# Two-layer modulated block with causal attention, gated matrix memory and spatial gating

A Trainium2 kernel in raw Bass, and a series of changes to it. Each change is traced through the code, then its result is given.

SP streams halves of the weight matrices through three slots of raw in the order of STREAM, with one semaphore raw_in per slot. ACT copies each half other than those of ada_w into w_hi, DVE subtracts that copy to form w_lo, and activations are split in the same way into act_hi and act_lo. PE multiplies into four acc banks and four work banks of PSUM, and ACT and DVE move the results to SBUF with the activation functions, norms and gates. Pool and ACT load the small parameters, and Pool builds identities, masks and selectors. Each engine runs its own program in the Block, and only explicit semaphore counts order the engines, the DMAs and the reuse of aliased buffers.

## The inputs

The reference program's inputs, by name, type and shape:

~~~text
x: float32 [1, 512, 1024]
c: float32 [1, 1024]
ln_g: float32 [2, 1024]
ada_w: float32 [2, 1024, 3072]
ada_b: float32 [2, 3072]
w_in: float32 [2, 1024, 3072]
w_out: float32 [2, 1024, 1024]
a_q_g: float32 [1, 64]
a_k_g: float32 [1, 64]
b_conv_w: float32 [1, 4, 512]
b_conv_b: float32 [1, 512]
b_wq: float32 [1, 128, 4, 4]
b_wk: float32 [1, 128, 4, 4]
b_wv: float32 [1, 128, 4, 4]
b_w_gates: float32 [1, 1536, 8]
b_b_gates: float32 [1, 8]
b_out_g: float32 [1, 512]
b_skip: float32 [1, 512]
c_ln_g: float32 [1, 1024]
c_ln_b: float32 [1, 1024]
c_ws: float32 [1, 8, 128, 128]
c_bs: float32 [1, 8, 128]
~~~

## The kernel

This version passes the check below. Parts that the changes do not touch are left out, as marked.

~~~python
from contextlib import ExitStack
import concourse.bass as bass
from concourse import mybir
F32 = mybir.dt.float32
F32R = mybir.dt.float32r
BF16 = mybir.dt.bfloat16
ALU = mybir.AluOpType
ACT = mybir.ActivationFunctionType
AX_X = mybir.AxisListType.X
P = 128
D = 1024
T = 512
KT = D // P
NT = T // P
CH = 512
KH = 4
AH = 8
DA = 64
MH = 4
VP = 130
NEG = -1e30
RAW = 3
SPLIT = 2
LNEXP = "natural_log_exp_and_others"
CHUNKS = [
# ... lines 26 to 34 left out
HALVES = [(c, kh) for c in range(len(CHUNKS)) for kh in CHUNKS[c][3]]
NHALF = len(HALVES)
ADA_FIRST = [(0, 2), (0, 3), (0, 0), (0, 1)]
ADA_LATER = [(0, 4), (0, 5), (1, 2), (1, 3), (1, 0), (1, 1), (1, 4), (1, 5)]
ADA = ADA_FIRST + ADA_LATER
GATE_ITEMS = [n for n, (_, cc) in enumerate(ADA) if cc >= 4]
MOD_ITEMS = [n for n, (_, cc) in enumerate(ADA) if cc < 4]
ADA_SLOT = {n: (2 * (n - 4), 1) for n in range(4, 12)} | {10: (13, 0), 11: (14, 1)}
ADA_USE_SLOT = {n: (s, g + 1) for n, (s, g) in ADA_SLOT.items()} | {10: (16, 2), 11: (17, 2)}
def plan_stream():
    stream = [("ada", n) for n in range(2 * len(ADA_FIRST))]
    ada = 2 * len(ADA_FIRST)
    for w in range(NHALF):
        stream.append(("w", w))
        if w % 2 == 1 and ada < 2 * len(ADA):
            stream += [("ada", ada), ("ada", ada + 1)]
            ada += 2
    return stream
STREAM = plan_stream()
PLACE = {item: n for n, item in enumerate(STREAM)}
ROWS = {}
for _name, _rows in (("ada_b", 48), ("ln_g", 16), ("c", 8), ("conv_w", 16), ("conv_b", 4), ("out_g", 4),
                     ("skip", 4), ("c_ln_g", 8), ("q_g", 1), ("k_g", 1)):
    ROWS[_name] = (sum(r for _, r in ROWS.values()), _rows)
NROWS = sum(r for _, r in ROWS.values())
UNITS = [(2 * p + e, i, e) for p in range(AH // 2) for i in range(NT) for e in range(2)]
NU = len(UNITS)
S_ORDER = (0, 1, 3, 2)
PAD = 256
def PT_ON_ACT(u):
    return UNITS[u][1] == 3
LAG = 2
ATT_SLOTS = {}
# ... lines 68 to 71 left out
YA_SPLIT = {8 * p + 11: p for p in range(3)} | {NU + LAG: 3}
Y_ORDER = (4, 5, 6, 7, 0, 1, 2, 3)
ATT_SLOTS[(12, 2)] = list(range(ATT_SLOTS[(12, 2)][0], NU + LAG + 1))
def build(nc, x, c, ln_g, ada_w, ada_b, w_in, w_out, a_q_g, a_k_g, b_conv_w, b_conv_b, b_wq, b_wk, b_wv,
          b_w_gates, b_b_gates, b_out_g, b_skip, c_ln_g, c_ln_b, c_ws, c_bs, out):
    with ExitStack() as ctx:
        def sb(name, shape, dt=F32):
            return ctx.enter_context(nc.sbuf_tensor(name, shape, dt))
        def sem(name):
            return ctx.enter_context(nc.semaphore(name))
        acc = [ctx.enter_context(nc.psum_tensor(f"acc{g}", [P, 512], F32)) for g in range(4)]
        work = [ctx.enter_context(nc.psum_tensor(f"work{g}", [P, 512], F32)) for g in range(4)]
# ... lines 84 to 137 left out
        bs_bc = gate_bc[:, :].rearrange("p (g t) -> p g t", g=8)
        expw = probs[:, :, :].rearrange("p a b -> p (a b)")
        xn = xc[:, :, :].rearrange("p (a b) t -> p a (b t)", a=2)
        gates_t = conv[:, 3, :]
        run = conv[0:4, 0:3, :].rearrange("p a t -> p (a t)").rearrange("p (b n) -> p b n", b=2)
        rows = probs[:, 2, 0:P]
        block_diag = wts[:, 512:640].rearrange("p (b o) -> p b o", o=4)
        wqkv = wts[:, 640:688].rearrange("p (m h o) -> p m h o", m=3, h=4)
        wg_pad = num[:, :, :].rearrange("p a b -> p (a b)")[:, 1040:1424].rearrange("p (b r) -> p b r", r=32)
        tmp = conv
        OFF = [0, 512, 896, 1152]
        def col(name, n, k=1):
            r = ROWS[name][0] + n
            return cols[:, r:r + k]
        raw_in = [sem(f"raw_in{s}") for s in range(RAW)]
        ada_used = sem("ada_used")
        w_hi_ready, w_lo_ready = sem("w_hi_ready"), sem("w_lo_ready")
        even_half_done, acc_ready = sem("even_half_done"), sem("acc_ready")
        acc_freed_act, acc_freed_dve = sem("acc_freed_act"), sem("acc_freed_dve")
        rows_in, x_in, small_in, ws_in, wg_in = (sem("rows_in"), [sem(f"x_in{t}") for t in range(NT)],
                                                 sem("small_in"), sem("ws_in"), sem("wg_in"))
        consts, pool_step, dve_step, act_step = sem("consts"), sem("pool_step"), sem("dve_step"), sem("act_step")
        wg_zero, pool_prep = sem("wg_zero"), sem("pool_prep")
        rows_t, cols_ready, c_ready = sem("rows_t"), sem("cols_ready"), sem("c_ready")
        ss_ready, ln_ready, xn_ready = sem("ss_ready"), sem("ln_ready"), sem("xn_ready")
        var_ready = sem("var_ready")
        xt_psum, xt_evac = sem("xt_psum"), sem("xt_evac")
        wm_psum, wm_evac, sg_psum0, sg_ready = sem("wm_psum"), sem("wm_evac"), sem("sg_psum0"), sem("sg_ready")
        ada_evac, modc_psum, mod_ready = sem("ada_evac"), sem("modc_psum"), sem("mod_ready")
        gate_b_in, gate_psum, gate_ready = sem("gate_b_in"), sem("gate_psum"), sem("gate_ready")
        h_exact, h_hi, h_ready = sem("h_exact"), sem("h_hi"), sem("h_ready")
        conv_step, xc_ready = sem("conv_step"), sem("xc_ready")
        wvt_psum, wvt_ready, eff_psum, eff_ready = (sem("wvt_psum"), sem("wvt_ready"), sem("eff_psum"),
                                                    sem("eff_ready"))
        mv_psum, mv_evac, mqk_psum, mqk_evac = sem("mv_psum"), sem("mv_evac"), sem("mqk_psum"), sem("mqk_evac")
        skip_done = sem("skip_done")
        g_psum, g_evac, gt_psum, gt_abs, gt_ln, lf_ready = (sem("g_psum"), sem("g_evac"), sem("gt_psum"),
                                                            sem("gt_abs"), sem("gt_ln"), sem("lf_ready"))
        cum_psum, a_ready, at_psum, m_rows, mc_psum, mc_ready, guard_ready = (
            sem("cum_psum"), sem("a_ready"), sem("at_psum"), sem("m_rows"), sem("mc_psum"), sem("mc_ready"),
            sem("guard_ready"))
        mb_psum, mexp, st_psum, wt_mult, wt_ready, pv_psum, num_evac = (
            sem("mb_psum"), sem("mexp"), sem("st_psum"), sem("wt_mult"), sem("wt_ready"), sem("pv_psum"),
            sem("num_evac"))
        hb_ready, hbt_psum, yb_part = sem("hb_ready"), sem("hbt_psum"), sem("yb_part")
        q_evac, k_evac, qk_ss, qk_ln, k_norm = (sem("q_evac"), sem("k_evac"), sem("qk_ss"),
                                                        sem("qk_ln"), sem("k_norm"))
        sq_used = sem("sq_used")
        qt_zero, qt_psum, kt_psum, qt_ready, kt_ready = (sem("qt_zero"), sem("qt_psum"), sem("kt_psum"),
                                                         sem("qt_ready"), sem("kt_ready"))
        s_psum, bias_ready, exp_ready, p_ready, pt_psum, pt_dve, pt_act, o_psum = (
            sem("s_psum"), sem("bias_ready"), sem("exp_ready"), sem("p_ready"), sem("pt_psum"), sem("pt_dve"),
# ... lines 190 to 207 left out
        def landed(eng, item):
            n = PLACE[item]
            eng.wait_ge(raw_in[n % RAW], 16 * (n // RAW + 1))
            return n % RAW
        def half_done(eng, w):
            if w % 2:
                eng.wait_ge(acc_ready, 4 * (w // 2) + 4)
            else:
                eng.wait_ge(even_half_done, w // 2 + 1)
        DVE_CHUNKS = [n for n, ch in enumerate(CHUNKS) if ch[5] in ("y0", "y1")]
        def acc_free(eng, chunk, g):
            before = sum(n < chunk for n in DVE_CHUNKS)
            if chunk in DVE_CHUNKS:
                eng.wait_ge(acc_freed_dve, 4 * before + g + 1)
            else:
                eng.wait_ge(acc_freed_act, 4 * (chunk - before) + g + 1)
        def what(w):
            return CHUNKS[HALVES[w][0]][5]
        block = ctx.enter_context(nc.Block())
        @block.sync
        def _(sp):
            for n, (kind, m) in enumerate(STREAM):
                if n >= RAW:
                    before = STREAM[n - RAW]
                    if before[0] == "ada":
                        sp.wait_ge(ada_used, before[1] + 1)
                    else:
                        sp.wait_ge(w_lo_ready, before[1] + 1)
                if kind == "ada":
                    layer, cc = ADA[m // 2]
                    src = ada_views[layer][:, KH * (m % 2):KH * (m % 2) + KH, CH * cc:CH * cc + CH]
                else:
                    chunk, kh = HALVES[m]
                    mat, layer, cc = CHUNKS[chunk][:3]
                    src = w_views[mat][layer][:, KH * kh:KH * kh + KH, CH * cc:CH * cc + CH]
                    if m == 15:
                        sp.wait_ge(s_psum, NU)
                        for t in range(NT):
                            sp.dma_start(xres[:, t, :], x_view[:, t, :]).then_inc(x_in[t], 16)
                sp.dma_start(raw[:, n % RAW, :, :], src).then_inc(raw_in[n % RAW], 16)
            for cc in range(2):
                for t in range(NT):
                    sp.wait_ge(out_ready, 4 * cc + t + 1)
                    sp.dma_start(out_view[:, t, CH * cc:CH * cc + CH],
                                 xres[:, t, CH * cc:CH * cc + CH]).then_inc(stored, 16)
            sp.wait_ge(stored, 16 * 8)
        @block.gpsimd
        def _(pool):
            count = [0]
            def link(ins):
                count[0] += 1
                ins.then_inc(pool_step, 1)
                pool.wait_ge(pool_step, count[0])
            link(pool.memset(wg_pad, 0.0))
            pool.dma_start(wg_pad[:, :, 0:8], b_w_gates[0].rearrange("(b p) r -> p b r", p=P)).then_inc(wg_in, 16)
            pool.dma_start(ws_raw, c_ws[0].rearrange("g t s -> t g s")).then_inc(ws_in, 16)
            pool.dma_start(lnb_bc, c_ln_b[0:1, :].to_broadcast((P, D))).then_inc(small_in, 16)
            pool.dma_start(gate_bc[:, :], c_bs[0:1].rearrange("a g t -> a (g t)").to_broadcast((P, D))).then_inc(small_in, 16)
            pool.dma_start(bg_bc[:, :], b_b_gates[0:1, :].to_broadcast((P, 8))).then_inc(small_in, 16)
            for m, w in enumerate((b_wq, b_wk, b_wv)):
                pool.dma_start(wqkv[:, m, :, :],
                               w[0].rearrange("(h b) i o -> (b i) h o", h=4)).then_inc(small_in, 16)
            link(pool.memset(ident[:], 0.0))
            pool.affine_select(out=ident[:], in_=ident[:], compare_op=ALU.not_equal, fill=1.0, base=0,
                               pattern=[[-1, P]], channel_multiplier=1).then_inc(consts, 1)
            link(pool.memset(c_pad[:], 0.0))
            pool.memset(ones[:], 1.0).then_inc(consts, 1)
            link(pool.memset(ident_bf[:], 0.0))
            pool.affine_select(out=ident_bf[:], in_=ident_bf[:], compare_op=ALU.not_equal, fill=1.0, base=0,
                               pattern=[[-1, P]], channel_multiplier=1).then_inc(consts, 1)
            link(pool.memset(causal_bf[:], 0.0))
            pool.affine_select(out=causal_bf[:], in_=causal_bf[:], compare_op=ALU.is_ge, fill=NEG, base=0,
                               pattern=[[-1, P]], channel_multiplier=1).then_inc(consts, 1)
            link(pool.memset(upper[:], 1.0))
            pool.affine_select(out=upper[:], in_=upper[:], compare_op=ALU.is_ge, fill=0.0, base=0,
                               pattern=[[1, P]], channel_multiplier=-1).then_inc(consts, 1)
            pool.wait_ge(ws_in, 16)
            pool.affine_select(out=ws_raw, in_=ws_raw, compare_op=ALU.is_ge, fill=0.0, base=0,
                               pattern=[[0, 8], [-1, P]], channel_multiplier=1).then_inc(pool_prep, 1)
            link(pool.memset(block_diag, 1.0))
            link(pool.affine_select(out=block_diag, in_=block_diag, compare_op=ALU.is_ge, fill=0.0, base=0,
# ... lines 289 to 302 left out
            pool.affine_select(out=head_sel[:], in_=head_sel[:], compare_op=ALU.not_equal, fill=1.0, base=0,
                               pattern=[[-1, MH], [0, P]], channel_multiplier=1).then_inc(pool_prep, 1)
            link(pool.memset(gate_sel[:], 0.0))
            for g in range(4):
                link(pool.affine_select(out=gate_sel[:], in_=gate_sel[:], compare_op=ALU.not_equal, fill=1.0,
                                        base=-32 * g, pattern=[[-1, 8]], channel_multiplier=1))
            pool.wait_ge(sg_psum0, 8)
            pool.memset(mvals[:, :, :, P:P + 1], 1.0).then_inc(pool_prep, 1)
            pool.memset(neg_m[:], 0.0).then_inc(pool_prep, 1)
            def gate_bias(n):
                layer, cc = ADA[n]
                pool.wait_ge(ada_evac, n + 1)
                if n > GATE_ITEMS[0]:
                    pool.wait_ge(gate_b_in, 16 * GATE_ITEMS.index(n))
                pool.dma_start(ada_row[1:2, n % 2, :], ada_b[layer:layer + 1, CH * cc:CH * cc + CH]).then_inc(gate_b_in, 16)
            gate_bias(4)
            gate_bias(5)
            pool.wait_ge(xc_ready, MH)
            pool.memset(run[:, :, 0:PAD], 0.0).then_inc(pool_prep, 1)
            for h in range(MH):
                for n, s in enumerate(S_ORDER):
                    pool.wait_ge(wt_mult, NT * h + n + 1)
                    blk = wts[:, OFF[s]:OFF[s] + P]
                    pool.affine_select(out=blk, in_=blk, compare_op=ALU.is_ge, fill=0.0, base=0,
                                       pattern=[[1, P]], channel_multiplier=-1).then_inc(wt_ready, 1)
            pool.wait_ge(st_psum, 4 * MH)
            pool.wait_ge(wt_ready, NT * MH)
            for e in range(2):
                if e:
                    pool.wait_ge(qt_zero, 1)
                pool.memset(xres[64 - 64 * e:P - 64 * e, :, CH * e:CH * e + CH], 0.0).then_inc(qt_zero, 1)
            gate_bias(10)
            gate_bias(11)
        @block.tensor
        def _(pe):
            def group(w, g):
# ... lines 339 to 377 left out
            def mod_cols(n, bank):
                pe.wait_ge(ada_evac, n + 1)
                for q in range(4):
                    last = pe.matmul(bank[:, q:q + 1], ada_row[:, n % 2, P * q:P * q + P], ones[:, 0:1],
                                     start=True, stop=True)
                last.then_inc(modc_psum, 1)
            def gate_row(n, bank):
                pe.wait_ge(ada_evac, n + 1)
                pe.wait_ge(gate_b_in, 16 * (GATE_ITEMS.index(n) + 1))
                pe.matmul(bank[:, :], ones[:, :], ada_row[:, n % 2, :], start=True, stop=True).then_inc(gate_psum, 1)
            pe.wait_ge(rows_in, 16 * 12)
            pe.wait_ge(consts, 2)
            pe.transpose(work[0][:, 0:NROWS], rows[0:NROWS, :], ident[0:NROWS, 0:NROWS]).then_inc(rows_t, 1)
            for t in range(NT):
                pe.wait_ge(xn_ready, t + 1)
                for hf in range(2):
                    n = 2 * t + hf
                    if n >= 4:
                        pe.wait_ge(xt_evac, n - 3)
# ... lines 397 to 400 left out
            pe.wait_ge(pool_prep, 1)
            pe.wait_ge(cols_ready, 1)
            for hf in range(2):
                for q in range(4):
# ... lines 405 to 407 left out
            for g in range(8):
                pe.wait_ge(wm_evac, g // 4 + 1)
                pe.matmul(work[g // 4][:, P * (g % 4):P * (g % 4) + P], lnb_bc[:, P * g:P * g + P], wm[:, g, :],
                          start=True, stop=True).then_inc(sg_psum0, 1)
            pe.wait_ge(c_ready, 1)
            for n in range(4):
                if n >= 1:
# ... lines 415 to 417 left out
            def wv_transposes():
                pe.wait_ge(consts, 5)
                pe.wait_ge(pool_prep, 2)
                pe.wait_ge(sg_ready, 2)
                for h in range(4):
                    last = pe.transpose(work[0][:, P * h:P * h + P], wbd[:, 2, h, :], ident[:, :])
                last.then_inc(wvt_psum, 1)
            def gate_eff():
                pe.wait_ge(wvt_ready, 1)
                pe.wait_ge(wg_in, 16)
                for h in range(4):
                    last = pe.matmul(work[1][:, 8 * h:8 * h + 8], wvt[:, h, :], wg_pad[:, 8 + h, 0:8],
                                     start=True, stop=True)
                last.then_inc(eff_psum, 1)
            def m_values(t):
                if t == 0:
                    pe.wait_ge(acc_freed_act, MH)
                    pe.wait_ge(eff_ready, 1)
                if t == 3:
                    pe.wait_ge(mv_evac, 1)
                for h in range(MH):
                    last = pe.matmul(work[t % 3][:, P * h:P * h + P], bx[:, h, 3 + P * t:3 + P * t + P],
                                     wbd[:, 2, h, :], start=True, stop=True)
                last.then_inc(mv_psum, 1)
            def m_qk(n):
                pe.wait_ge(mv_evac, 4)
                pe.wait_ge(xc_ready, n % 4 + 1)
                pe.wait_ge(pool_prep, 4)
                if n >= 3:
# ... lines 447 to 464 left out
            def cumulate():
                pe.wait_ge(lf_ready, 1)
                pe.matmul(work[2][:, 0:16], upper[:, :], gt[:, 4, :], start=True, stop=False)
                pe.matmul(work[2][:, 0:16], ones[:, :], pre[:, :, :].rearrange("p t h -> p (t h)"), start=False,
                          stop=True).then_inc(cum_psum, 1)
            def a_rows():
                pe.wait_ge(a_ready, 1)
                for t in range(NT):
                    last = pe.transpose(work[0][0:4, P * t:P * t + P], gt[:, 6, 4 * t:4 * t + 4], ident[:, :])
                last.then_inc(at_psum, 1)
            def m_cols():
                pe.wait_ge(m_rows, 1)
                for t in range(NT):
                    last = pe.transpose(work[1][:, 4 * t:4 * t + 4], neg_m[0:4, P * t:P * t + P], ident[0:4, 0:4])
                last.then_inc(mc_psum, 1)
            def m_scores(h):
# ... lines 481 to 486 left out
                for s, bank, at in ((0, 1, 0), (1, 2, 0), (3, 2, 384)):
                    n = T - P * s
                    pe.matmul(work[bank][:, at:at + n], mk[:, h, P * s:P * s + P], mq[:, h, P * s:T],
                              start=True, stop=True).then_inc(st_psum, 1)
            def m_scores2(h):
                pe.wait_ge(mexp, NT * (h + 1))
                pe.matmul(work[0][:, 0:256], mk[:, h, 256:384], mq[:, h, 256:T], start=True,
                          stop=True).then_inc(st_psum, 1)
            def m_values_out(h):
                pe.wait_ge(wt_ready, NT * (h + 1))
                for t in range(NT):
                    bank = work[1 + t // 2]
# ... lines 499 to 514 left out
            def qk_transposes(n):
                if n == 0:
                    pe.wait_ge(q_evac, 4)
                    pe.wait_ge(num_evac, 2 * MH)
                if n == 4:
                    pe.wait_ge(k_norm, 4)
                if 2 <= n < 6:
                    pe.wait_ge(qt_ready, n - 1)
# ... lines 523 to 529 left out
            def a_scores(u):
                h, i, e = UNITS[u]
                if u < 2:
                    pe.wait_ge(qt_ready, 4)
                    pe.wait_ge(kt_ready, 4)
                    pe.wait_ge(qt_zero, 2)
                else:
                    pe.wait_ge(exp_ready, u - 1)
# ... lines 538 to 564 left out
            def pt_done(eng, u):
                n = sum(PT_ON_ACT(v) for v in range(u + 1))
                if PT_ON_ACT(u):
                    eng.wait_ge(pt_act, n)
                else:
                    eng.wait_ge(pt_dve, u + 1 - n)
# ... lines 571 to 594 left out
            def at(slot, job):
                extra.setdefault(slot, []).append(job)
# ... lines 597 to 622 left out
            def ada_later(n):
                pe.wait_ge(*bank3_free[n])
                ada_pair(n, work[3])
# ... lines 626 to 644 left out
        def _(act_e):
            count = [0]
            def link(ins):
                count[0] += 1
                ins.then_inc(act_step, 1)
                act_e.wait_ge(act_step, count[0])
            def copy(dst, src):
                return nc.scalar.activation(dst, src, ACT.Copy)
            def rsqrt(y, v, ready, n, done):
                act_e.wait_ge(ready, n)
                link(nc.scalar.activation(y, v, ACT.Ln))
                nc.scalar.activation(y, y, ACT.Exp, scale=-0.5).then_inc(done, 1)
            def split_hi(w):
                s = landed(act_e, ("w", w))
                if w >= SPLIT:
                    half_done(act_e, w - SPLIT)
                copy(w_hi[:, w % SPLIT, :, :], raw[:, s, :, :]).then_inc(w_hi_ready, 1)
            def ada_out(n):
                act_e.wait_ge(ada_used, 2 * n + 2)
                copy(ada_row[:, n % 2, :], work[3][:, :]).then_inc(ada_evac, 1)
            flat = [("ada_b", ada_b), ("ln_g", ln_g), ("c", c)]
            for name, a in flat:
                r, n = ROWS[name]
                act_e.dma_start(rows[r:r + n, :], a.rearrange("l (j f) -> (l j) f", f=P)).then_inc(rows_in, 16)
            for name, a in (("conv_w", b_conv_w[0]), ("conv_b", b_conv_b), ("out_g", b_out_g), ("skip", b_skip),
                            ("c_ln_g", c_ln_g)):
                r, n = ROWS[name]
                act_e.dma_start(rows[r:r + n, :], a.rearrange("l (j f) -> (l j) f", f=P)).then_inc(rows_in, 16)
            for name, a in (("q_g", a_q_g), ("k_g", a_k_g)):
                r = ROWS[name][0]
                for e in range(2):
                    act_e.dma_start(rows[r:r + 1, DA * e:DA * e + DA], a).then_inc(rows_in, 16)
            for t in range(NT):
                act_e.dma_start(xres[:, t, :], x_view[:, t, :]).then_inc(x_in[t], 16)
            nc.scalar.preload_act_table_set("silu_and_others")
            for t in range(NT):
                act_e.wait_ge(x_in[t], 16)
                nc.scalar.activation(act[:, 2 * t:2 * t + 2, :].rearrange("p a b -> p (a b)"), xres[:, t, :], ACT.Square,
                                     accum_out=rms[:, 0, t:t + 1]).then_inc(ss_ready, 1)
            act_e.wait_ge(cols_ready, 1)
            act_e.wait_ge(consts, 2)
            nc.scalar.activation(c_pad[:, :, 0], col("c", 0, 8), ACT.Silu).then_inc(c_ready, 1)
            nc.scalar.preload_act_table_set(LNEXP)
            rsqrt(rms[:, 2, 0:4], rms[:, 1, 0:4], var_ready, 1, ln_ready)
            for n in range(8):
                act_e.wait_ge(xt_psum, n + 1)
                t, hf = n // 2, n % 2
                copy(act[:, 4 * hf:4 * hf + 4, P * t:P * t + P],
                     acc[n % 4][:, :].rearrange("p (k q) -> p k q", k=4)).then_inc(xt_evac, 1)
            for hf in range(2):
                act_e.wait_ge(wm_psum, hf + 1)
                copy(wm[:, 4 * hf:4 * hf + 4, :], work[hf][:, :].rearrange("p (k q) -> p k q", k=4)).then_inc(wm_evac, 1)
            for n in range(4):
                ada_out(n)
            split_hi(0)
            for k in range(KT):
                act_e.wait_ge(h_exact, k + 1)
                copy(act_hi[:, k, :], act[:, k, :]).then_inc(h_hi, 1)
            todo = {}
            def at(slot, job):
                todo.setdefault(slot, []).append(job)
            def acc_wait(w, g):
                act_e.wait_ge(acc_ready, 4 * (w // 2) + g + 1)
            def bx_out(g):
                acc_wait(1, g)
                copy(bx[:, g, 3:3 + T], acc[g][:, :]).then_inc(acc_freed_act, 1)
            def gate_act(w, g, k):
                acc_wait(w, g)
                nc.scalar.activation(act[:, k, :], acc[g][:, :], ACT.Silu).then_inc(acc_freed_act, 1)
            def mv_out(t):
                act_e.wait_ge(mv_psum, t + 1)
                if t == 0:
                    act_e.wait_ge(pool_prep, 7)
                copy(mvals[:, t, :, 0:P], work[t % 3][:, :].rearrange("p (h v) -> p h v", h=MH)).then_inc(mv_evac, 1)
            def xc_out(h):
                act_e.wait_ge(conv_step, 12 + h + 1)
                nc.scalar.activation(xc[:, h, :], conv[:, h, :], ACT.Silu).then_inc(xc_ready, 1)
            def mqk_out(n):
                act_e.wait_ge(mqk_psum, n + 1)
                copy((mq if n < 4 else mk)[:, n % 4, :], work[n % 3][:, :]).then_inc(mqk_evac, 1)
            def gates_out():
                act_e.wait_ge(g_psum, 1)
                copy(gates_t[:, :], work[0][:, :]).then_inc(g_evac, 1)
            def gates_log():
                nc.scalar.preload_act_table_set(LNEXP)
                act_e.wait_ge(gt_abs, 1)
                link(nc.scalar.activation(gt[:, 3, :], gt[:, 2, :], ACT.Exp, scale=-1.0))
                nc.scalar.activation(gt[:, 3, :], gt[:, 3, :], ACT.Ln, bias=1.0).then_inc(gt_ln, 1)
            def guard():
                act_e.wait_ge(mc_ready, 1)
                nc.scalar.activation(gt[:, 9, :], gt[:, 7, :], ACT.Exp).then_inc(guard_ready, 1)
            def m_exps(h):
                act_e.wait_ge(mb_psum, h + 1)
                for s in S_ORDER:
                    n = T - P * s
                    nc.scalar.activation(expw[:, OFF[s]:OFF[s] + n], work[0][:, P * s:T], ACT.Exp,
                                         bias=gt[:, 6, 4 * s + h:4 * s + h + 1]).then_inc(mexp, 1)
            def num_out(h):
                for a in range(2):
                    act_e.wait_ge(pv_psum, 2 * h + a + 1)
                    dst = num[:, :, :].rearrange("p (t h) v -> p t h v", t=NT)[:, 2 * a:2 * a + 2, h, 0:P + 1]
                    src = work[1 + a][:, :].rearrange("p (t v) -> p t v", t=2)[:, :, 0:P + 1]
                    copy(dst, src).then_inc(num_evac, 1)
            def qk_out(w, g, dst, evac):
# ... lines 749 to 751 left out
                if n >= 2:
                    act_e.wait_ge(sq_used, n - 1)
                nc.scalar.activation(conv[:, n % 2, :], acc[g][:, :], ACT.Square).then_inc(acc_freed_act, 1)
            def v_out(g):
                acc_wait(11, g)
                copy(avals[:, g, :], acc[g][:, :]).then_inc(acc_freed_act, 1)
            def qt_out(p):
                act_e.wait_ge(qt_psum, p + 1)
# ... lines 760 to 782 left out
            def y_hi_part(n):
                k = Y_ORDER[n]
                half_done(act_e, 11)
                act_e.wait_ge(y_exact, n + 1)
                copy(act_hi[:, k, :], act[:, k, :]).then_inc(y_hi, 1)
            def x1_square(t):
                act_e.wait_ge(x1_ready, t + 1)
                nc.scalar.activation(probs[:, :, :].rearrange("p a b -> p (a b)")[:, 0:D], xres[:, t, :], ACT.Square,
                                     accum_out=rms[:, 0, 4 + t:5 + t]).then_inc(ss1_ready, 1)
                rsqrt(rms[:, 2, 4 + t:5 + t], rms[:, 1, 4 + t:5 + t], var1_ready, t + 1, ln1_ready)
            def h1_hi_part(t):
                act_e.wait_ge(h1_exact, KT * (t + 1))
                copy(act_hi[:, :, P * t:P * t + P], act[:, :, P * t:P * t + P]).then_inc(h1_hi, 1)
            def gelu_v(w, g):
                cc = (w - 17) // 2
                acc_wait(w, g)
                nc.scalar.activation(vg[:, g, CH * cc:CH * cc + CH], acc[g][:, :],
                                     ACT.Gelu_apprx_tanh).then_inc(acc_freed_act, 1)
            def cv_rsqrt():
                nc.scalar.preload_act_table_set(LNEXP)
                rsqrt(rms[:, 2, 0:4], rms[:, 1, 0:4], cvar_ready, 1, cln_ready)
                nc.scalar.preload_act_table_set("gelu_apprx_tanh_and_others")
            def gelu_u(w, g):
                acc_wait(w, g)
                k = g + 4 * ((w - 21) // 2)
                nc.scalar.activation(act[:, k, :], acc[g][:, :], ACT.Gelu_apprx_tanh).then_inc(acc_freed_act, 1)
            def silu_z(w, g):
                n = g + 4 * ((w - 25) // 2)
                acc_wait(w, g)
                if n >= 4:
                    act_e.wait_ge(z1_exact, n - 3)
                nc.scalar.activation(tmp[:, n % 4, :], acc[g][:, :], ACT.Silu).then_inc(acc_freed_act, 1)
            def z1_hi_part(k):
                half_done(act_e, 27)
                act_e.wait_ge(z1_exact, k + 1)
                copy(act_hi[:, k, :], act[:, k, :]).then_inc(z1_hi, 1)
# ... lines 819 to 879 left out
        def _(dve):
            v_e = nc.vector
            count = [0]
            def link(ins):
                count[0] += 1
                ins.then_inc(dve_step, 1)
                dve.wait_ge(dve_step, count[0])
            def refine(y, v, t):
                link(v_e.tensor_tensor(t, y, y, ALU.mult))
                link(v_e.tensor_tensor(t, t, v, ALU.mult))
                link(v_e.tensor_scalar(t, t, -0.5, 1.5, ALU.mult, ALU.add))
                link(v_e.tensor_tensor(y, y, t, ALU.mult))
            def minus(dst, whole, hi):
                return v_e.tensor_tensor(dst, whole, hi.bitcast(F32), ALU.subtract)
            def split_lo(w):
                dve.wait_ge(w_hi_ready, w + 1)
                s = landed(dve, ("w", w))
                minus(w_lo[:, w % SPLIT, :, :], raw[:, s, :, :], w_hi[:, w % SPLIT, :, :]).then_inc(w_lo_ready, 1)
            def mod_out(n):
                layer, cc = ADA[n]
                dve.wait_ge(modc_psum, MOD_ITEMS.index(n) + 1)
                dst = mod[:, layer, 4 * cc:4 * cc + 4]
                ins = v_e.tensor_tensor(dst, work[3][:, 0:4], col("ada_b", 24 * layer + 4 * cc, 4), ALU.add)
                if cc >= 2:
                    link(ins)
                    ins = v_e.scalar_tensor_tensor(out=gain[:, layer, 4 * cc - 8:4 * cc - 4], in0=dst, scalar=1.0,
                                                   in1=col("ln_g", 8 * layer + 4 * cc - 8, 4), op0=ALU.add,
                                                   op1=ALU.mult)
                ins.then_inc(mod_ready, 1)
            def gate_out(n):
                cc = ADA[n][1]
                dve.wait_ge(gate_psum, GATE_ITEMS.index(n) + 1)
                v_e.tensor_copy(gate_bc[:, CH * (cc - 4):CH * (cc - 3)], work[3][:, :]).then_inc(gate_ready, 1)
            dve.wait_ge(rows_t, 1)
            v_e.tensor_copy(cols[:, :], work[0][:, 0:NROWS]).then_inc(cols_ready, 1)
            dve.wait_ge(ss_ready, NT)
            v_e.tensor_scalar(rms[:, 1, 0:4], rms[:, 0, 0:4], 1.0 / D, 1e-6, ALU.mult, ALU.add).then_inc(var_ready, 1)
            dve.wait_ge(ln_ready, 1)
            refine(rms[:, 2, 0:4], rms[:, 1, 0:4], rms[:, 3, 0:4])
            for t in range(NT):
                v_e.tensor_scalar(xres[:, t, :], xres[:, t, :], rms[:, 2, t:t + 1], None, ALU.mult).then_inc(xn_ready, 1)
            dve.wait_ge(small_in, 16 * 6)
            for a in range(2):
                dve.wait_ge(sg_psum0, 4 * a + 4)
                v_e.tensor_tensor(sg_add[:, 4 * a:4 * a + 4, :], work[a][:, :].rearrange("p (g t) -> p g t", g=4),
                                  bs_bc[:, 4 * a:4 * a + 4, :], ALU.add).then_inc(sg_ready, 1)
            for n in range(4):
                mod_out(n)
            dve.wait_ge(mod_ready, 4)
            dve.wait_ge(xt_evac, 8)
            def h_part(k):
                v_e.tensor_scalar(act[:, k, :], act[:, k, :], gain[:, 0, k:k + 1], mod[:, 0, k:k + 1], ALU.mult,
                                  ALU.add).then_inc(h_exact, 1)
            def h_lo_part(k):
                dve.wait_ge(h_hi, k + 1)
                minus(act_lo[:, k, :], act[:, k, :], act_hi[:, k, :]).then_inc(h_ready, 1)
            h_part(0)
            h_part(1)
            split_lo(0)
            for k in range(KT):
                if k + 2 < KT:
                    h_part(k + 2)
                h_lo_part(k)
            todo = {}
            def at(slot, job):
                todo.setdefault(slot, []).append(job)
            def wvt_out():
                dve.wait_ge(wvt_psum, 1)
                v_e.tensor_copy(wvt, work[0][:, :].rearrange("p (h c) -> p h c", h=4)).then_inc(wvt_ready, 1)
            def eff_out():
                dve.wait_ge(eff_psum, 1)
                v_e.tensor_copy(wg_pad[:, 8:12, 0:8],
                                work[1][:, 0:32].rearrange("p (h r) -> p h r", h=4)).then_inc(eff_ready, 1)
            def conv_tap(j, h):
                w = col("conv_w", 4 * j + h)
                if j == 0:
                    dve.wait_ge(acc_freed_act, h + 1)
                    dve.wait_ge(pool_prep, 5)
                    ins = v_e.tensor_scalar(conv[:, h, :], bx[:, h, 0:T], w, col("conv_b", h), ALU.mult, ALU.add)
                else:
                    dve.wait_ge(conv_step, 4 * (j - 1) + h + 1)
                    ins = v_e.scalar_tensor_tensor(out=conv[:, h, :], in0=bx[:, h, j:j + T], scalar=w,
                                                   in1=conv[:, h, :], op0=ALU.mult, op1=ALU.add)
                ins.then_inc(conv_step, 1)
            def skip_part():
                dve.wait_ge(mqk_psum, 8)
                for h in range(MH):
                    last = v_e.tensor_scalar(xc[:, h, :], xc[:, h, :], col("skip", h), None, ALU.mult)
                last.then_inc(skip_done, 1)
# ... lines 969 to 986 left out
            def a_cols():
                dve.wait_ge(cum_psum, 1)
                v_e.tensor_copy(gt[:, 5, :], work[2][:, 0:16])
                v_e.tensor_tensor(gt[:, 6, :], gt[:, 0, :], work[2][:, 0:16], ALU.subtract).then_inc(a_ready, 1)
# ... lines 991 to 1000 left out
            def m_exponent():
                dve.wait_ge(mc_psum, 1)
                v_e.tensor_tensor(gt[:, 7, :], work[1][:, 0:16], gt[:, 5, :], ALU.subtract).then_inc(mc_ready, 1)
            def weights(h, part):
                if part == 0 and h:
                    dve.wait_ge(pv_psum, 2 * h)
                for n, s in enumerate(S_ORDER):
                    if (n == 3) != (part == 1):
                        continue
                    dve.wait_ge(st_psum, NT * h + (1, 3, 3, 4)[n])
                    dve.wait_ge(mexp, NT * h + n + 1)
                    bank, at_ = {0: (1, 0), 1: (2, 0), 3: (2, 384), 2: (0, 0)}[s]
                    m = T - P * s
                    v_e.scalar_tensor_tensor(out=wts[:, OFF[s]:OFF[s] + m], in0=work[bank][:, at_:at_ + m],
                                             scalar=float(P) ** -0.5, in1=expw[:, OFF[s]:OFF[s] + m], op0=ALU.mult,
                                             op1=ALU.mult).then_inc(wt_mult, 1)
# ... lines 1017 to 1025 left out
            def square_sums(n):
                dve.wait_ge(acc_freed_act, 12 + n + 1)
                v_e.tensor_reduce(qs[:, 0, 8 * n:8 * n + 8], conv[:, n % 2, :].rearrange("p (h d) -> p h d", h=AH),
                                  AX_X, ALU.add).then_inc(sq_used, 1)
            def norms():
                dve.wait_ge(sq_used, 8)
                v_e.tensor_scalar(qs[:, 1, :], qs[:, 0, :], 1.0 / DA, 1e-6, ALU.mult, ALU.add).then_inc(qk_ss, 1)
                dve.wait_ge(guard_ready, 1)
                link(v_e.scalar_tensor_tensor(out=gt[:, 8, :], in0=num[:, :, P], scalar=-1.0, in1=num[:, :, P],
# ... lines 1035 to 1039 left out
                v_e.tensor_scalar(gt[:, 8, :], gt[:, 11, :], 1e-5, None, ALU.add).then_inc(mvar_ready, 1)
                dve.wait_ge(qk_ln, 1)
                refine(qs[:, 2, :], qs[:, 1, :], qs[:, 3, :])
                link(v_e.tensor_scalar(qs[:, 4, :], qs[:, 2, :], float(DA) ** -0.5, None, ALU.mult))
                for t in range(NT):
                    v = k_raw[:, t, :].rearrange("p (h d) -> p h d", h=AH)
                    v_e.tensor_tensor(v, v, qs[:, 2, 32 + 8 * t:40 + 8 * t].unsqueeze(2).to_broadcast((P, AH, DA)),
                                      ALU.mult).then_inc(k_norm, 1)
            def hb_part():
                dve.wait_ge(mln_ready, 1)
# ... lines 1050 to 1055 left out
            def kt_out(p):
                dve.wait_ge(kt_psum, p + 1)
                v_e.tensor_scalar(kt[:, p, :], work[p % 2][:, :], col("k_g", 0), None, ALU.mult).then_inc(kt_ready, 1)
            def yb_out(h):
                dve.wait_ge(hbt_psum, h + 1)
# ... lines 1061 to 1064 left out
                dve.wait_ge(yb_part, h + 1)
                dve.wait_ge(acc_freed_act, 12)
                v_e.tensor_tensor(act[:, 4 + h, :], act[:, 4 + h, :], xc[:, h, :], ALU.mult).then_inc(y_exact, 1)
            def attention(u):
                if u < NU:
# ... lines 1070 to 1093 left out
            def ya_out(p):
                dve.wait_ge(o_psum, p + 1)
                v_e.tensor_tensor(act[:, p, :], work[3][:, :], act[:, p, :], ALU.mult).then_inc(y_exact, 1)
            def y_lo_part(n):
                k = Y_ORDER[n]
                dve.wait_ge(y_hi, n + 1)
                minus(act_lo[:, k, :], act[:, k, :], act_hi[:, k, :]).then_inc(y_ready, 1)
            def residual(w, g, done):
                cc = CHUNKS[HALVES[w][0]][2]
# ... lines 1103 to 1106 left out
                if w == 13:
                    dve.wait_ge(x_in[g], 32)
                ins = v_e.tensor_tensor(xres[:, g, CH * cc:CH * cc + CH], xres[:, g, CH * cc:CH * cc + CH],
                                        tmp[:, g, :], ALU.add)
# ... lines 1111 to 1122 left out
            def h1_part(t):
                dve.wait_ge(h1_psum, t + 1)
                dve.wait_ge(mod_ready, 8)
                for k in range(KT):
                    v_e.tensor_scalar(act[:, k, P * t:P * t + P], work[k // 4][:, P * (k % 4):P * (k % 4) + P],
                                      gain[:, 1, k:k + 1], mod[:, 1, k:k + 1], ALU.mult, ALU.add).then_inc(h1_exact, 1)
            def h1_lo_part(t):
                dve.wait_ge(h1_hi, t + 1)
                cs = slice(P * t, P * t + P)
                minus(act_lo[:, :, cs], act[:, :, cs], act_hi[:, :, cs]).then_inc(h1_ready, 1)
# ... lines 1133 to 1156 left out
            def z_out(n):
                dve.wait_ge(acc_freed_act, 40 + n + 1)
                dve.wait_ge(us_ready, n + 1)
                v_e.tensor_tensor(act[:, n, :], act[:, n, :], tmp[:, n % 4, :], ALU.mult).then_inc(z1_exact, 1)
            def z1_lo_part(k):
                dve.wait_ge(z1_hi, k + 1)
                minus(act_lo[:, k, :], act[:, k, :], act_hi[:, k, :]).then_inc(z1_ready, 1)
# ... lines 1164 to 1229 left out
_INS = ["x", "c", "ln_g", "ada_w", "ada_b", "w_in", "w_out", "a_q_g", "a_k_g", "b_conv_w", "b_conv_b", "b_wq", "b_wk",
        "b_wv", "b_w_gates", "b_b_gates", "b_out_g", "b_skip", "c_ln_g", "c_ln_b", "c_ws", "c_bs"]
def kernel(**inputs):
# ... lines 1233 to 1238 left out
    for name in _INS:
        a = _np.ascontiguousarray(inputs[name])
        arrays[f"in_{name}_dram"] = a
        args.append(nc.dram_tensor(f"in_{name}_dram", a.shape, _mybir.dt.from_np(a.dtype), kind="ExternalInput").ap())
    args.append(nc.dram_tensor("out_0_dram", (1, T, D), _mybir.dt.float32, kind="ExternalOutput").ap())
# ... lines 1244 to 1247 left out
~~~

## The check

Each version is built for the chip and then run in the instruction-level simulator with its race detector on. The run must end, and the outputs must be finite and agree with the reference within bounds. A version can fail by a data race (a PSUM bank conflict among them), a semaphore race, a deadlock, NaN or inf, wrong values, a read of memory that it has not written, or a refusal by the build. The simulator fills memory that was never written with NaN and refuses most reads of bytes that still belong to an earlier tile.

## Change 1, to the kernel above

~~~diff
--- before.py
+++ after.py
@@ -144,6 +144,7 @@
         block_diag = wts[:, 512:640].rearrange("p (b o) -> p b o", o=4)
         wqkv = wts[:, 640:688].rearrange("p (m h o) -> p m h o", m=3, h=4)
         wg_pad = num[:, :, :].rearrange("p a b -> p (a b)")[:, 1040:1424].rearrange("p (b r) -> p b r", r=32)
+        junk = xn
         tmp = conv
         OFF = [0, 512, 896, 1152]
         def col(name, n, k=1):
@@ -166,7 +167,7 @@
         ada_evac, modc_psum, mod_ready = sem("ada_evac"), sem("modc_psum"), sem("mod_ready")
         gate_b_in, gate_psum, gate_ready = sem("gate_b_in"), sem("gate_psum"), sem("gate_ready")
         h_exact, h_hi, h_ready = sem("h_exact"), sem("h_hi"), sem("h_ready")
-        conv_step, xc_ready = sem("conv_step"), sem("xc_ready")
+        bx_ready, conv_step, xc_ready, z_ready = sem("bx_ready"), sem("conv_step"), sem("xc_ready"), sem("z_ready")
         wvt_psum, wvt_ready, eff_psum, eff_ready = (sem("wvt_psum"), sem("wvt_ready"), sem("eff_psum"),
                                                     sem("eff_ready"))
         mv_psum, mv_evac, mqk_psum, mqk_evac = sem("mv_psum"), sem("mv_evac"), sem("mqk_psum"), sem("mqk_evac")
@@ -180,7 +181,7 @@
             sem("mb_psum"), sem("mexp"), sem("st_psum"), sem("wt_mult"), sem("wt_ready"), sem("pv_psum"),
             sem("num_evac"))
         hb_ready, hbt_psum, yb_part = sem("hb_ready"), sem("hbt_psum"), sem("yb_part")
-        q_evac, k_evac, qk_ss, qk_ln, k_norm = (sem("q_evac"), sem("k_evac"), sem("qk_ss"),
+        q_evac, k_evac, v_evac, qk_ss, qk_ln, k_norm = (sem("q_evac"), sem("k_evac"), sem("v_evac"), sem("qk_ss"),
                                                         sem("qk_ln"), sem("k_norm"))
         sq_used = sem("sq_used")
         qt_zero, qt_psum, kt_psum, qt_ready, kt_ready = (sem("qt_zero"), sem("qt_psum"), sem("kt_psum"),
@@ -312,8 +313,6 @@
             def gate_bias(n):
                 layer, cc = ADA[n]
                 pool.wait_ge(ada_evac, n + 1)
-                if n > GATE_ITEMS[0]:
-                    pool.wait_ge(gate_b_in, 16 * GATE_ITEMS.index(n))
                 pool.dma_start(ada_row[1:2, n % 2, :], ada_b[layer:layer + 1, CH * cc:CH * cc + CH]).then_inc(gate_b_in, 16)
             gate_bias(4)
             gate_bias(5)
@@ -326,10 +325,7 @@
                     pool.affine_select(out=blk, in_=blk, compare_op=ALU.is_ge, fill=0.0, base=0,
                                        pattern=[[1, P]], channel_multiplier=-1).then_inc(wt_ready, 1)
             pool.wait_ge(st_psum, 4 * MH)
-            pool.wait_ge(wt_ready, NT * MH)
             for e in range(2):
-                if e:
-                    pool.wait_ge(qt_zero, 1)
                 pool.memset(xres[64 - 64 * e:P - 64 * e, :, CH * e:CH * e + CH], 0.0).then_inc(qt_zero, 1)
             gate_bias(10)
             gate_bias(11)
@@ -431,7 +427,7 @@
                 last.then_inc(eff_psum, 1)
             def m_values(t):
                 if t == 0:
-                    pe.wait_ge(acc_freed_act, MH)
+                    pe.wait_ge(bx_ready, MH)
                     pe.wait_ge(eff_ready, 1)
                 if t == 3:
                     pe.wait_ge(mv_evac, 1)
@@ -679,7 +675,7 @@
             nc.scalar.preload_act_table_set("silu_and_others")
             for t in range(NT):
                 act_e.wait_ge(x_in[t], 16)
-                nc.scalar.activation(act[:, 2 * t:2 * t + 2, :].rearrange("p a b -> p (a b)"), xres[:, t, :], ACT.Square,
+                nc.scalar.activation(junk[:, t % 2, :], xres[:, t, :], ACT.Square,
                                      accum_out=rms[:, 0, t:t + 1]).then_inc(ss_ready, 1)
             act_e.wait_ge(cols_ready, 1)
             act_e.wait_ge(consts, 2)
@@ -1007,7 +1003,7 @@
                 for n, s in enumerate(S_ORDER):
                     if (n == 3) != (part == 1):
                         continue
-                    dve.wait_ge(st_psum, NT * h + (1, 3, 3, 4)[n])
+                    dve.wait_ge(st_psum, NT * h + n + 1)
                     dve.wait_ge(mexp, NT * h + n + 1)
                     bank, at_ = {0: (1, 0), 1: (2, 0), 3: (2, 384), 2: (0, 0)}[s]
                     m = T - P * s
~~~

The change declares three semaphores, makes m_values wait on bx_ready, drops Pool waits on gate_b_in, wt_ready and qt_zero, sends the Square output to junk, and alters the st_psum counts in weights. Two things are to be checked: whether bx_ready reaches MH before m_values(0) needs it, and whether PE has finished writing work[2] when weights reads its block for s = 1.

`bx_out` ends in `.then_inc(acc_freed_act, 1)`. The diff introduces the name bx_ready and uses it only in `pe.wait_ge(bx_ready, MH)`, so the count stays 0 against 4 and `m_values(0)` would never start.

m_scores raises st_psum for s = 0 in work[1], then s = 1 in `work[2]` columns 0 to 383, then s = 3 in columns 384 to 511. With `NT * h + n + 1`, weights reads s = 1 at count 2, while the third matmul may still write that bank. This place fails too, and dropping the gate_b_in wait lets two loads share one count.

All of these lie behind the Square pass: PE's first `xn_ready` follows ln_ready, var_ready and `ss_ready` 4. In that pass `junk[:, t % 2, :]` is half 0 of xc for t = 0 and again for t = 2. Between the two writes ACT waits only on `x_in[1]` and `x_in[2]`; ss_ready is awaited by DVE. Two ACT writes of one range with no wait or explicit drain between them that covers the first are a data race for the check. On the chip this pair alone would do no harm, since the squares are scratch and only the sums in rms are used.

Verdict: it fails with a data race.

Result: the version failed with a data race.

~~~text
RaceCondition: Single-core race (core 0)
WRITE(xc) without proper synchronization with prior op WRITE(xc) which is Activation instruction #17, but this WRITE is only synchronized with Activation instructions through #0.
Prior Instruction I-2856 : ACT Activation wait:S[x_in0]>=16 out=[dt.float32@xc_set:[[2048, 128], [1, 1024]], dt.float32@rms_set:[[32, 128], [1, 1]]] in=[dt.float32@xres_set:[[4096, 128], [1, 1024]], 0, 1, 0] func=ActivationFunctionType.Square  update:S[ss_ready]++1
Current Instruction I-2860 : ACT Activation wait:S[x_in2]>=16 out=[dt.float32@xc_set:[[2048, 128], [1, 1024]], dt.float32@rms_set+2:[[32, 128], [1, 1]]] in=[dt.float32@xres_set+2048:[[4096, 128], [1, 1024]], 0, 1, 0] func=ActivationFunctionType.Square  update:S[ss_ready]++1
~~~

## Change 2, to the kernel above

~~~diff
--- before.py
+++ after.py
@@ -43,8 +43,9 @@
 ADA_USE_SLOT = {n: (s, g + 1) for n, (s, g) in ADA_SLOT.items()} | {10: (16, 2), 11: (17, 2)}
 def plan_stream():
     stream = [("ada", n) for n in range(2 * len(ADA_FIRST))]
+    stream.insert(4, ("w", 0))
     ada = 2 * len(ADA_FIRST)
-    for w in range(NHALF):
+    for w in range(1, NHALF):
         stream.append(("w", w))
         if w % 2 == 1 and ada < 2 * len(ADA):
             stream += [("ada", ada), ("ada", ada + 1)]
@@ -53,7 +54,7 @@
 STREAM = plan_stream()
 PLACE = {item: n for n, item in enumerate(STREAM)}
 ROWS = {}
-for _name, _rows in (("ada_b", 48), ("ln_g", 16), ("c", 8), ("conv_w", 16), ("conv_b", 4), ("out_g", 4),
+for _name, _rows in (("ada_b", 48), ("ln_g", 16), ("conv_w", 16), ("conv_b", 4), ("out_g", 4),
                      ("skip", 4), ("c_ln_g", 8), ("q_g", 1), ("k_g", 1)):
     ROWS[_name] = (sum(r for _, r in ROWS.values()), _rows)
 NROWS = sum(r for _, r in ROWS.values())
@@ -141,6 +142,7 @@
         gates_t = conv[:, 3, :]
         run = conv[0:4, 0:3, :].rearrange("p a t -> p (a t)").rearrange("p (b n) -> p b n", b=2)
         rows = probs[:, 2, 0:P]
+        c_row = conv[0:KT, 0, 0:P]
         block_diag = wts[:, 512:640].rearrange("p (b o) -> p b o", o=4)
         wqkv = wts[:, 640:688].rearrange("p (m h o) -> p m h o", m=3, h=4)
         wg_pad = num[:, :, :].rearrange("p a b -> p (a b)")[:, 1040:1424].rearrange("p (b r) -> p b r", r=32)
@@ -158,7 +160,8 @@
                                                  sem("small_in"), sem("ws_in"), sem("wg_in"))
         consts, pool_step, dve_step, act_step = sem("consts"), sem("pool_step"), sem("dve_step"), sem("act_step")
         wg_zero, pool_prep = sem("wg_zero"), sem("pool_prep")
-        rows_t, cols_ready, c_ready = sem("rows_t"), sem("cols_ready"), sem("c_ready")
+        rows_t, cols_ready = sem("rows_t"), sem("cols_ready")
+        c_in, c_psum, c_ready = sem("c_in"), sem("c_psum"), sem("c_ready")
         ss_ready, ln_ready, xn_ready = sem("ss_ready"), sem("ln_ready"), sem("xn_ready")
         var_ready = sem("var_ready")
         xt_psum, xt_evac = sem("xt_psum"), sem("xt_evac")
@@ -267,11 +270,6 @@
             for m, w in enumerate((b_wq, b_wk, b_wv)):
                 pool.dma_start(wqkv[:, m, :, :],
                                w[0].rearrange("(h b) i o -> (b i) h o", h=4)).then_inc(small_in, 16)
-            link(pool.memset(ident[:], 0.0))
-            pool.affine_select(out=ident[:], in_=ident[:], compare_op=ALU.not_equal, fill=1.0, base=0,
-                               pattern=[[-1, P]], channel_multiplier=1).then_inc(consts, 1)
-            link(pool.memset(c_pad[:], 0.0))
-            pool.memset(ones[:], 1.0).then_inc(consts, 1)
             link(pool.memset(ident_bf[:], 0.0))
             pool.affine_select(out=ident_bf[:], in_=ident_bf[:], compare_op=ALU.not_equal, fill=1.0, base=0,
                                pattern=[[-1, P]], channel_multiplier=1).then_inc(consts, 1)
@@ -385,8 +383,10 @@
                 pe.wait_ge(ada_evac, n + 1)
                 pe.wait_ge(gate_b_in, 16 * (GATE_ITEMS.index(n) + 1))
                 pe.matmul(bank[:, :], ones[:, :], ada_row[:, n % 2, :], start=True, stop=True).then_inc(gate_psum, 1)
-            pe.wait_ge(rows_in, 16 * 12)
             pe.wait_ge(consts, 2)
+            pe.wait_ge(c_in, 16)
+            pe.transpose(work[2][:, 0:KT], c_row, ident[0:KT, 0:KT]).then_inc(c_psum, 1)
+            pe.wait_ge(rows_in, 16 * 11)
             pe.transpose(work[0][:, 0:NROWS], rows[0:NROWS, :], ident[0:NROWS, 0:NROWS]).then_inc(rows_t, 1)
             for t in range(NT):
                 pe.wait_ge(xn_ready, t + 1)
@@ -662,7 +662,8 @@
             def ada_out(n):
                 act_e.wait_ge(ada_used, 2 * n + 2)
                 copy(ada_row[:, n % 2, :], work[3][:, :]).then_inc(ada_evac, 1)
-            flat = [("ada_b", ada_b), ("ln_g", ln_g), ("c", c)]
+            act_e.dma_start(c_row, c.rearrange("l (j f) -> (l j) f", f=P)).then_inc(c_in, 16)
+            flat = [("ada_b", ada_b), ("ln_g", ln_g)]
             for name, a in flat:
                 r, n = ROWS[name]
                 act_e.dma_start(rows[r:r + n, :], a.rearrange("l (j f) -> (l j) f", f=P)).then_inc(rows_in, 16)
@@ -674,16 +675,13 @@
                 r = ROWS[name][0]
                 for e in range(2):
                     act_e.dma_start(rows[r:r + 1, DA * e:DA * e + DA], a).then_inc(rows_in, 16)
-            for t in range(NT):
-                act_e.dma_start(xres[:, t, :], x_view[:, t, :]).then_inc(x_in[t], 16)
             nc.scalar.preload_act_table_set("silu_and_others")
+            act_e.wait_ge(c_psum, 1)
+            nc.scalar.activation(c_pad[:, :, 0], work[2][:, 0:KT], ACT.Silu).then_inc(c_ready, 1)
             for t in range(NT):
                 act_e.wait_ge(x_in[t], 16)
                 nc.scalar.activation(act[:, 2 * t:2 * t + 2, :].rearrange("p a b -> p (a b)"), xres[:, t, :], ACT.Square,
                                      accum_out=rms[:, 0, t:t + 1]).then_inc(ss_ready, 1)
-            act_e.wait_ge(cols_ready, 1)
-            act_e.wait_ge(consts, 2)
-            nc.scalar.activation(c_pad[:, :, 0], col("c", 0, 8), ACT.Silu).then_inc(c_ready, 1)
             nc.scalar.preload_act_table_set(LNEXP)
             rsqrt(rms[:, 2, 0:4], rms[:, 1, 0:4], var_ready, 1, ln_ready)
             for n in range(8):
@@ -695,8 +693,9 @@
                 act_e.wait_ge(wm_psum, hf + 1)
                 copy(wm[:, 4 * hf:4 * hf + 4, :], work[hf][:, :].rearrange("p (k q) -> p k q", k=4)).then_inc(wm_evac, 1)
             for n in range(4):
+                if n == 2:
+                    split_hi(0)
                 ada_out(n)
-            split_hi(0)
             for k in range(KT):
                 act_e.wait_ge(h_exact, k + 1)
                 copy(act_hi[:, k, :], act[:, k, :]).then_inc(h_hi, 1)
@@ -924,6 +923,8 @@
                 v_e.tensor_tensor(sg_add[:, 4 * a:4 * a + 4, :], work[a][:, :].rearrange("p (g t) -> p g t", g=4),
                                   bs_bc[:, 4 * a:4 * a + 4, :], ALU.add).then_inc(sg_ready, 1)
             for n in range(4):
+                if n == 3:
+                    split_lo(0)
                 mod_out(n)
             dve.wait_ge(mod_ready, 4)
             dve.wait_ge(xt_evac, 8)
@@ -935,7 +936,6 @@
                 minus(act_lo[:, k, :], act[:, k, :], act_hi[:, k, :]).then_inc(h_ready, 1)
             h_part(0)
             h_part(1)
-            split_lo(0)
             for k in range(KT):
                 if k + 2 < KT:
                     h_part(k + 2)
~~~

The change advances ("w", 0) in STREAM with its split, gives c its own load and transpose through c_row, and removes ACT's first xres loads and Pool's building of ident, c_pad and ones. Two things are to be checked: whether xres is loaded and x_in[t] reaches 16 before the Square pass, and whether ident, c_pad and ones are written before the consts waits admit their readers.

ACT's loop that loaded xres is deleted, and SP's remaining load stands under `if m == 15:`. SP does not get there. `("w", 0)` has place 4 and slot 1, and place 7 reuses the slot behind `w_lo_ready` 1. `split_lo(0)` waits for w_hi_ready 1, and `split_hi(0)` stands on ACT behind the Square pass, whose first wait is `x_in[0]` at 16. That circle is closed with `x_in[0]` at 0.

ACT reaches that wait only through `act_e.wait_ge(c_psum, 1)`, so the constants are met first. With the four Pool statements gone, ident_bf raises consts to 1 and causal_bf raises it to 2, and `pe.wait_ge(consts, 2)` passes on those two. `c_in` reaches 16 from the c_row load at the head of ACT's queue.

PE then runs `pe.transpose(work[2][:, 0:KT], c_row, ident[0:KT, 0:KT])`, which reads 8 by 8 elements of ident. The memset and affine_select that wrote ident are among the removed lines. PE's first instruction reads memory that was never written, before ACT can stop at `x_in[0]`.

Verdict: it reads memory that it has not written, or goes out of bounds.

Result: the version read memory that it had not written, or went out of bounds.

~~~text
RuntimeError: Attempt to read data for sbuf tensor ident (id: 22) accessed memory that's uninitialized
~~~

## Change 3, to the kernel above

~~~diff
--- before.py
+++ after.py
@@ -43,8 +43,9 @@
 ADA_USE_SLOT = {n: (s, g + 1) for n, (s, g) in ADA_SLOT.items()} | {10: (16, 2), 11: (17, 2)}
 def plan_stream():
     stream = [("ada", n) for n in range(2 * len(ADA_FIRST))]
+    stream.insert(4, ("w", 0))
     ada = 2 * len(ADA_FIRST)
-    for w in range(NHALF):
+    for w in range(1, NHALF):
         stream.append(("w", w))
         if w % 2 == 1 and ada < 2 * len(ADA):
             stream += [("ada", ada), ("ada", ada + 1)]
@@ -53,7 +54,7 @@
 STREAM = plan_stream()
 PLACE = {item: n for n, item in enumerate(STREAM)}
 ROWS = {}
-for _name, _rows in (("ada_b", 48), ("ln_g", 16), ("c", 8), ("conv_w", 16), ("conv_b", 4), ("out_g", 4),
+for _name, _rows in (("ada_b", 48), ("ln_g", 16), ("conv_w", 16), ("conv_b", 4), ("out_g", 4),
                      ("skip", 4), ("c_ln_g", 8), ("q_g", 1), ("k_g", 1)):
     ROWS[_name] = (sum(r for _, r in ROWS.values()), _rows)
 NROWS = sum(r for _, r in ROWS.values())
@@ -141,6 +142,7 @@
         gates_t = conv[:, 3, :]
         run = conv[0:4, 0:3, :].rearrange("p a t -> p (a t)").rearrange("p (b n) -> p b n", b=2)
         rows = probs[:, 2, 0:P]
+        c_row = conv[0:KT, 0, 0:P]
         block_diag = wts[:, 512:640].rearrange("p (b o) -> p b o", o=4)
         wqkv = wts[:, 640:688].rearrange("p (m h o) -> p m h o", m=3, h=4)
         wg_pad = num[:, :, :].rearrange("p a b -> p (a b)")[:, 1040:1424].rearrange("p (b r) -> p b r", r=32)
@@ -158,7 +160,8 @@
                                                  sem("small_in"), sem("ws_in"), sem("wg_in"))
         consts, pool_step, dve_step, act_step = sem("consts"), sem("pool_step"), sem("dve_step"), sem("act_step")
         wg_zero, pool_prep = sem("wg_zero"), sem("pool_prep")
-        rows_t, cols_ready, c_ready = sem("rows_t"), sem("cols_ready"), sem("c_ready")
+        rows_t, cols_ready = sem("rows_t"), sem("cols_ready")
+        c_in, c_psum, c_ready = sem("c_in"), sem("c_psum"), sem("c_ready")
         ss_ready, ln_ready, xn_ready = sem("ss_ready"), sem("ln_ready"), sem("xn_ready")
         var_ready = sem("var_ready")
         xt_psum, xt_evac = sem("xt_psum"), sem("xt_evac")
@@ -226,6 +229,8 @@
         block = ctx.enter_context(nc.Block())
         @block.sync
         def _(sp):
+            for t in range(NT):
+                sp.dma_start(xres[:, t, :], x_view[:, t, :]).then_inc(x_in[t], 16)
             for n, (kind, m) in enumerate(STREAM):
                 if n >= RAW:
                     before = STREAM[n - RAW]
@@ -258,6 +263,11 @@
                 count[0] += 1
                 ins.then_inc(pool_step, 1)
                 pool.wait_ge(pool_step, count[0])
+            link(pool.memset(ident[:], 0.0))
+            pool.affine_select(out=ident[:], in_=ident[:], compare_op=ALU.not_equal, fill=1.0, base=0,
+                               pattern=[[-1, P]], channel_multiplier=1).then_inc(consts, 1)
+            link(pool.memset(c_pad[:], 0.0))
+            pool.memset(ones[:], 1.0).then_inc(consts, 1)
             link(pool.memset(wg_pad, 0.0))
             pool.dma_start(wg_pad[:, :, 0:8], b_w_gates[0].rearrange("(b p) r -> p b r", p=P)).then_inc(wg_in, 16)
             pool.dma_start(ws_raw, c_ws[0].rearrange("g t s -> t g s")).then_inc(ws_in, 16)
@@ -385,8 +395,10 @@
                 pe.wait_ge(ada_evac, n + 1)
                 pe.wait_ge(gate_b_in, 16 * (GATE_ITEMS.index(n) + 1))
                 pe.matmul(bank[:, :], ones[:, :], ada_row[:, n % 2, :], start=True, stop=True).then_inc(gate_psum, 1)
-            pe.wait_ge(rows_in, 16 * 12)
             pe.wait_ge(consts, 2)
+            pe.wait_ge(c_in, 16)
+            pe.transpose(work[2][:, 0:KT], c_row, ident[0:KT, 0:KT]).then_inc(c_psum, 1)
+            pe.wait_ge(rows_in, 16 * 11)
             pe.transpose(work[0][:, 0:NROWS], rows[0:NROWS, :], ident[0:NROWS, 0:NROWS]).then_inc(rows_t, 1)
             for t in range(NT):
                 pe.wait_ge(xn_ready, t + 1)
@@ -662,7 +674,8 @@
             def ada_out(n):
                 act_e.wait_ge(ada_used, 2 * n + 2)
                 copy(ada_row[:, n % 2, :], work[3][:, :]).then_inc(ada_evac, 1)
-            flat = [("ada_b", ada_b), ("ln_g", ln_g), ("c", c)]
+            act_e.dma_start(c_row, c.rearrange("l (j f) -> (l j) f", f=P)).then_inc(c_in, 16)
+            flat = [("ada_b", ada_b), ("ln_g", ln_g)]
             for name, a in flat:
                 r, n = ROWS[name]
                 act_e.dma_start(rows[r:r + n, :], a.rearrange("l (j f) -> (l j) f", f=P)).then_inc(rows_in, 16)
@@ -674,16 +687,13 @@
                 r = ROWS[name][0]
                 for e in range(2):
                     act_e.dma_start(rows[r:r + 1, DA * e:DA * e + DA], a).then_inc(rows_in, 16)
-            for t in range(NT):
-                act_e.dma_start(xres[:, t, :], x_view[:, t, :]).then_inc(x_in[t], 16)
             nc.scalar.preload_act_table_set("silu_and_others")
+            act_e.wait_ge(c_psum, 1)
+            nc.scalar.activation(c_pad[:, :, 0], work[2][:, 0:KT], ACT.Silu).then_inc(c_ready, 1)
             for t in range(NT):
                 act_e.wait_ge(x_in[t], 16)
                 nc.scalar.activation(act[:, 2 * t:2 * t + 2, :].rearrange("p a b -> p (a b)"), xres[:, t, :], ACT.Square,
                                      accum_out=rms[:, 0, t:t + 1]).then_inc(ss_ready, 1)
-            act_e.wait_ge(cols_ready, 1)
-            act_e.wait_ge(consts, 2)
-            nc.scalar.activation(c_pad[:, :, 0], col("c", 0, 8), ACT.Silu).then_inc(c_ready, 1)
             nc.scalar.preload_act_table_set(LNEXP)
             rsqrt(rms[:, 2, 0:4], rms[:, 1, 0:4], var_ready, 1, ln_ready)
             for n in range(8):
@@ -695,8 +705,9 @@
                 act_e.wait_ge(wm_psum, hf + 1)
                 copy(wm[:, 4 * hf:4 * hf + 4, :], work[hf][:, :].rearrange("p (k q) -> p k q", k=4)).then_inc(wm_evac, 1)
             for n in range(4):
+                if n == 2:
+                    split_hi(0)
                 ada_out(n)
-            split_hi(0)
             for k in range(KT):
                 act_e.wait_ge(h_exact, k + 1)
                 copy(act_hi[:, k, :], act[:, k, :]).then_inc(h_hi, 1)
@@ -924,6 +935,8 @@
                 v_e.tensor_tensor(sg_add[:, 4 * a:4 * a + 4, :], work[a][:, :].rearrange("p (g t) -> p g t", g=4),
                                   bs_bc[:, 4 * a:4 * a + 4, :], ALU.add).then_inc(sg_ready, 1)
             for n in range(4):
+                if n == 3:
+                    split_lo(0)
                 mod_out(n)
             dve.wait_ge(mod_ready, 4)
             dve.wait_ge(xt_evac, 8)
@@ -935,7 +948,6 @@
                 minus(act_lo[:, k, :], act[:, k, :], act_hi[:, k, :]).then_inc(h_ready, 1)
             h_part(0)
             h_part(1)
-            split_lo(0)
             for k in range(KT):
                 if k + 2 < KT:
                     h_part(k + 2)
~~~

The change advances ("w", 0) in STREAM with its split, routes c through c_row and work[2], moves the first xres loads to SP, and builds ident, c_pad and ones first on Pool. Two things are to be checked: whether SP's w_lo_ready wait for the reused raw slot closes no cycle through split_hi, split_lo and mod_out, and whether c_psum orders c_pad's memset before the Silu write.

`("w", 0)` has place 4 and slot 1, and place 7, `("ada", 6)`, waits for `w_lo_ready` 1. `split_hi(0)` stands behind `ada_out(1)` on ACT, and `split_lo(0)` stands behind `mod_out(2)` on DVE. `mod_out(2)` needs modc_psum 3, then ada_evac 3, then `ada_used` 6, which counts ada items 0 to 5 at places 0 to 3, 5 and 6. All of these precede place 7, so the wait closes no circle.

At Pool's head, `link` finishes the memset of c_pad before the memset of ones raises consts to 2. PE's transpose of c_row waits for that count and raises `c_psum`, which the Silu awaits, so this memset precedes the Silu write.

The old build still stands further down Pool's queue, behind wg_pad's memset and eight DMA issues. Up to its `link(pool.memset(ident[:], 0.0))` Pool waits only on pool_step, while PE, admitted by consts 2 and `c_in` 16, reads `ident[0:KT, 0:KT]`. The memset can zero ident under that read, which is a data race. The old c_pad memset can likewise wipe the Silu output, but it follows the ident memset on the same queue.

Verdict: it fails with a data race.

Result: the version failed with a data race.

~~~text
RaceCondition: Single-core race (core 0)
WRITE(ident) without proper synchronization with prior op READ(ident) which is PE instruction #1, but this WRITE is only synchronized with PE instructions through #0.
Prior Instruction I-333 :  PE Matmult wait:S[c_in]>=16 out=[dt.float32@work2_set:[[512, 128], [1, 8]]] in=[dt.float32@ident_set:[[128, 8], [1, 8]], dt.float32@conv_set:[[2048, 8], [1, 128]]] start_tensor_calc=True stop_tensor_calc=True is_transpose=True tile_size=(32, 128) tile_position=(0, 0)  update:S[c_psum]++1
Current Instruction I-207 :  PL Memset out=[dt.float32@ident_set:[[128, 128], [1, 128]]] mode=Const constant=0  update:S[pool_step]++1
~~~
